# A change to a kernel

A Trainium2 kernel in Tile. Each change is traced through the code before it is run; then its result is given, and at the end why.

## The inputs

From the reference program:

~~~python
D_MODEL = 1024
BATCH = 1
SEQ = 512
DEPTH = 1
CHUNK = 64
QBLK = 128
N_MIXERS = 4
N_MEM = 256
ATT_HEADS = 16
ATT_HD = D_MODEL // ATT_HEADS
ML_HEADS = 4
ML_DK = D_MODEL // 2 // ML_HEADS
ML_DV = D_MODEL // ML_HEADS
GLA_HEADS = 4
GLA_DK = D_MODEL // 2 // GLA_HEADS
GLA_DV = D_MODEL // GLA_HEADS
GLA_RANK = 16
GLA_TAU = 16.0
XA_HEADS = 4
XA_HD = D_MODEL // XA_HEADS
D_FF = 2816
CONV_W = 3
DN_ALPHA = (2.0 * DEPTH) ** 0.25
DN_BETA = (8.0 * DEPTH) ** -0.25
LN_EPS = 1e-5
RMS_EPS = 1e-6
FOX_F_BIAS = 2.0
ML_F_BIAS = 3.0
SB_IN = 3 * D_MODEL
FOX_IN = 3 * D_MODEL + ATT_HEADS
ML_WIDTHS = [ML_HEADS * ML_DK, ML_HEADS * ML_DK, ML_HEADS * ML_DV, ML_HEADS * ML_DV, ML_HEADS, ML_HEADS]
GLA_WIDTHS = [GLA_HEADS * GLA_DK, GLA_HEADS * GLA_DK, GLA_HEADS * GLA_DV, GLA_HEADS * GLA_DV, GLA_RANK]
F32 = jnp.float32
HEAD_A = 64
N_HEADS_A = 8
C_A = N_HEADS_A * HEAD_A
R_DECAY = 64
R_ICLR = 64
R_VRES = 32
GN_EPS = HEAD_A * 1e-5
C_B = 512
C_C = 512
N_POOL_GROUPS = 4
def setup_inputs(seed=0):
    out = dict(first_inputs(seed))
    for name, value in second_inputs(seed + 1).items():
        if name != "x":
            out[name + "_2"] = value
    return out
def setup_inputs(seed=0):
    import zlib
    import numpy as np
    out = dict(_drawn_inputs(seed))
    spreads = {}
    factors = {'ffn_conv_b': 4.148,
     'rwkv_w_up_2': 28.766,
     'rwkv_a0_2': 4.333,
     'rwkv_k_k_2': 13.595,
     'rwkv_gn_b_2': 7.606,
     'rwkv_k_a_2': 2.693}
    for name, (base, spread) in spreads.items():
        noise = np.random.default_rng([zlib.crc32(name.encode()), seed]).standard_normal(out[name].shape)
        drawn = base * np.exp(spread * noise) if base else spread * noise
        out[name] = __import__('jax').numpy.asarray(drawn.astype(out[name].dtype))
    for name, factor in factors.items():
        out[name] = (out[name] * factor).astype(out[name].dtype)
    return out
~~~

## The kernel

This version passes the check below. Parts that the changes do not touch are left out, as marked.

~~~python
import math
from contextlib import ExitStack
import concourse.bass as bass
import concourse.tile as tile
from concourse import mybir
from concourse._compat import with_exitstack
from concourse.masks import make_identity
F32 = mybir.dt.float32
F32R = mybir.dt.float32r
I32 = mybir.dt.int32
AF = mybir.ActivationFunctionType
ALU = mybir.AluOpType
PSUM = bass.MemoryType.PSUM
P = 128
S = 512
D = 1024
KC = D // P
NT = S // P
M = 256
HD = 64
NPAIR = 8
FF = 2816
NF = FF // P
ALPHA = 2.0 ** 0.25
LN_EPS = 1e-5
RMS_EPS = 1e-6
MAGIC = 0x5F3759DF
COLS = {}
# ... lines 29 to 35 left out
GN_EPS = 64e-5
def f32(ap):
    return ap.bitcast(F32)
class Split:
    def __init__(self, hi, lo):
        self.hi, self.lo = hi, lo
@with_exitstack
def model_kernel(ctx: ExitStack, tc: tile.TileContext, a: dict, out: bass.AP, dbg: dict):
    nc = tc.nc
    stop = dbg.get("stop")
    V, G, A, T = nc.vector, nc.gpsimd, nc.scalar, nc.tensor
    ctx.enter_context(tc.manual_schedule())
    const = ctx.enter_context(tc.tile_pool(name="const", bufs=1))
    wp = ctx.enter_context(tc.tile_pool(name="wp", bufs=1))
    big = ctx.enter_context(tc.tile_pool(name="big", bufs=1))
    sm = ctx.enter_context(tc.tile_pool(name="sm", bufs=1))
    psp = ctx.enter_context(tc.tile_pool(name="psp", bufs=1, space=PSUM))
    ALLS = slice(None)
    tok = lambda t: slice(t * P, (t + 1) * P)
# ... lines 55 to 57 left out
    def bank(tag, name, shape=None):
        return psp.tile(shape or [P, S], F32, tag=tag, bufs={"g": 3, "a": 2, "b": 2, "c": 1}[tag], name=name)
    def bigt(name, shape, dt=F32R):
        return big.tile(shape, dt, tag="B", bufs=5, name=name)
    def big_split(name, shape):
        return Split(bigt(name + "h", shape), bigt(name + "l", shape))
    def sub(s, *idx):
        return Split(s.hi[idx], s.lo[idx])
    units = []
# ... lines 67 to 69 left out
    RAW, CONV = 2, 4
    ahead, lo_ring = [3], [V]
    def w_load():
        i = loaded[0]
        if i >= len(units) or i >= conved[0] + RAW:
            return False
        raws[i] = wp.tile([P, 1024], F32, tag="wr", bufs=RAW, name="wr")
        nc.sync.dma_start(raws[i], units[i])
        loaded[0] += 1
        return True
    def w_conv():
# ... lines 81 to 90 left out
        else:
            w = Split(wp.tile([P, 1024], F32R, tag="wh", bufs=CONV, name="wh"),
                      wp.tile([P, 1024], F32R, tag="wl", bufs=CONV, name="wl"))
# ... lines 94 to 101 left out
    def w_take():
        i = taken[0]
        taken[0] += 1
        while i not in ready:
            w_load()
            if not w_conv():
                assert i in ready, "no room for the weights"
        return ready.pop(i)
    def w_done(n=1):
        freed[0] += n
    def pump():
        w_load()
        if conved[0] < taken[0] + ahead[0]:
            w_conv()
        w_load()
    def view(w, k, n):
        return Split(w.hi.rearrange("p (k n) -> p k n", k=k, n=n), w.lo.rearrange("p (k n) -> p k n", k=k, n=n))
    back = []
    clock = [0]
    QUANT = dbg.get("quant", 1700)
    def tick():
        pump()
        for b in list(back):
            if b[1] > 0:
                b[1] -= 1
                continue
            try:
                b[1] = (next(b[0]) or 1) - 1
            except StopIteration:
                back.remove(b)
    def drain():
        while back:
            tick()
    def until(done):
        while not done():
            tick()
    def beside(gen, wait=0):
        back.append([gen, wait])
    def mm(ps, l, r, start, stop):
        T.matmul(ps, l, r, start=start, stop=stop)
        clock[0] += max(r.shape[-1], 256) / 2.4
        if clock[0] >= QUANT:
            clock[0] = 0
            return True
        return False
    def mm3(ps, pairs, start=True, stop=True, ticks=True):
        n = len(pairs)
        for z in range(3):
            for j, (l, r) in enumerate(pairs):
                due = mm(ps, (l.hi, l.hi, l.lo)[z], (r.hi, r.lo, r.hi)[z], start=start and z == 0 and j == 0,
                         stop=stop and z == 2 and j == n - 1)
                if due and ticks:
                    tick()
    def split_from(ps, hi, lo):
        A.copy(hi, ps)
        V.tensor_tensor(lo, ps, f32(hi), ALU.subtract)
    def split_to(x, hi, lo):
        A.copy(hi, x)
        G.tensor_tensor(lo, x, f32(hi), ALU.subtract)
        return Split(hi, lo)
    def gemm_T(ps, w, x, t0=0, t1=S):
        wv = view(w, KC, P)
        mm3(ps, [(sub(wv, ALLS, k), sub(x, ALLS, k, slice(t0, t1))) for k in range(KC)])
    def chunk(x, n=S, tag="g"):
        ps = bank(tag, "ps_chunk")
        gemm_T(ps[:, 0:n], w_take(), x, 0, n)
        w_done()
        return ps
    def chunks_by_halves(tags, x, between):
        pss = [bank(t, "ps_lead") for t in tags]
        ws = [w_take() for _ in tags]
        for h in range(2):
            for c, (ps, w) in enumerate(zip(pss, ws)):
                gemm_T(ps[:, h * 256:(h + 1) * 256], w, x, h * 256, (h + 1) * 256)
                if h == 0:
                    between(c)
                else:
                    w_done()
        return pss
    def rsqrt(v, eps):
        n = v.shape[1]
        new = lambda name: sm.tile([P, n], F32, tag=f"rs{n}", bufs=12, name=name)
        ve, nv, y, t = new("rs_v"), new("rs_n"), new("rs_y"), new("rs_t")
        V.tensor_scalar(ve, v, eps, None, ALU.add)
        V.tensor_scalar(nv, v, eps, -0.5, ALU.add, ALU.mult)
        V.tensor_scalar(y.bitcast(I32), ve.bitcast(I32), -0.5, float(MAGIC), ALU.mult, ALU.add)
        for _ in range(3):
            if n == 1:
                V.scalar_tensor_tensor(t, y, nv, y, ALU.mult, ALU.mult)
            else:
                V.tensor_tensor(t, y, y, ALU.mult)
                V.tensor_tensor(t, t, nv, ALU.mult)
            V.scalar_tensor_tensor(y, t, 1.5, y, ALU.add, ALU.mult)
        return y
    def col(name, j=0, n=1):
        o = COLS[name] + j
        return colp[:, o:o + n]
    def row_param(make, src, name):
        t = make(name, [P, D])
        nc.sync.dma_start(t, src.partition_broadcast(P))
        return t
    parts = [(0, 14), (14, 22)]
    def rows_units(name, *steps):
        for n, cs in steps:
            for c in cs:
                if n:
                    spare_units.add(len(units))
                units.append(a[name][n, c])
    for hp in range(NPAIR):
        qk = [a["w_qk"][hp], a["w_qk"][NPAIR + hp]]
        v = lambda g: [a["w_v"][g, 0], a["w_v"][g, 1]]
        units += qk + v(0) if hp == 0 else qk + v((hp + 1) // 2) if hp % 2 and hp < 7 else qk
    units += [a["w_xk"][c] for c in range(8)]
# ... lines 215 to 217 left out
    rows_units("w_xo", (0, range(3)), (1, range(3)), (0, [3]), (1, [3]))
    for f0, f1 in parts:
        units += [a["w_ff"][j] for c in range(f0, f1) for j in (c, NF + c)]
        if f1 == NF:
            rows_units("w_dn", *[(n, range(f0 // 2, f1 // 2)) for n in range(2)])
        else:
            units += [a["w_dn"][n, c] for n in range(2) for c in range(f0 // 2, f1 // 2)]
    units += [a["w_in"][16]]
    units += [a["w_in"][4 * n + p] for p in (0, 1) for n in range(3)]
    units += [a["w_in"][c + i] for i in range(4) for c in (21, 25, 17, 29)]
    merge_units = lambda n: [u for d in range(0, 8, 2)
                             for u in (a["w_in"][41 + 8 * n + d], a["w_br"][n, d // 2], a["w_in"][42 + 8 * n + d])]
    units += merge_units(1)
# ... lines 231 to 240 left out
    at = at_ctx.enter_context(tc.tile_pool(name="at", bufs=1))
    def att(tag, bufs, name, shape=None, dt=F32):
        return at.tile(shape or [P, S], dt, tag=tag, bufs=bufs, name=name)
    def load_x(k):
        x_raw[k] = att("w", 5, "xr")
        nc.scalar.dma_start(x_raw[k], a["xT"][k])
    def conv_x(k):
        xr = x_raw.pop(k)
        A.copy(xT.hi[:, k], xr)
        V.tensor_tensor(xT.lo[:, k], xr, f32(xT.hi[:, k]), ALU.subtract)
    om = const.tile([P, 17], F32, name="om")
    oka = const.tile([P, 4], F32, name="oka")
    bd1 = const.tile([P, 2, HD], F32, name="bd1")
    tri = const.tile([P, 2, 32], F32, name="tri")
    wup = const.tile([P, 512], F32, name="wup")
    def small_constants():
        V.tensor_scalar(om, col("mu", 0, 17), -1.0, 1.0, ALU.mult, ALU.add)
        V.tensor_scalar(oka, col("k_a", 0, 4), -1.0, 1.0, ALU.mult, ALU.add)
        nc.sync.dma_start(wup[0:64], a["w_up"])
        nc.sync.dma_start(wup[64:128], a["a_up"])
# ... lines 261 to 282 left out
    colp = const.tile([P, a["cols"].shape[1]], F32, name="colp")
    nc.sync.dma_start(colp, a["cols"])
    ident = const.tile([P, P], F32, name="ident")
    make_identity(nc, ident)
    masks = at.tile([P, 3, S], F32, name="masks")
# ... lines 288 to 291 left out
    def gemm_qk():
        ps = chunk(xT)
        r = Split(att("qk", 8, "qkh", dt=F32R), att("qk", 8, "qkl", dt=F32R))
        split_from(ps, r.hi, r.lo)
        return r
    vws = []
    def gemm_v(vs, t):
        if not vws:
            vws.extend(view(w_take(), 4, 256) for _ in range(2))
        ps = bank("g", "ps_v", [P, 2, 2, HD])
        mm3(ps.rearrange("p a b d -> p (a b d)"),
            [(sub(xT, ALLS, k, tok(t)), sub(vws[k // 4], ALLS, k % 4)) for k in range(KC)])
        if t == NT - 1:
            vws.clear()
# ... lines 306 to 310 left out
    def attention(hp, q, k, vs):
        w, wT = {}, {}
        def scores(ps, e, i, o):
            n = (i + 1) * P
            mm3(ps[:, o:o + n], [(sub(q, hrow(e), tok(i)), sub(k, hrow(e), slice(0, n)))], ticks=False)
        def weights_of(pss, m):
            keep = att("keep", 2, "keep")
            n = S // len(pss)
            for j, ps in enumerate(pss):
                A.activation(keep[:, j * n:(j + 1) * n], ps[:, 0:n], AF.Sigmoid, scale=-0.125)
            r = att("r", 2, "r")
            V.tensor_tensor_scan(r[:, ::-1], keep[:, ::-1], masks[:, m, ::-1], 1.0, ALU.mult, ALU.max)
            t = att("w", 5, "w")
            G.tensor_tensor(t[:, 0:S - 1], r[:, 1:S], r[:, 0:S - 1], ALU.subtract)
            zero = {0: t[:, 127:512:384], 1: t[:, 511:512], 2: t[:, 255:512:256]}[m]
            G.memset(zero, 0.0)
            return t
        def group(parts):
            ps = bank("b", "ps_t", [P, 4, P])
            s = Split(att("wth", 5, "wth", dt=F32R), att("wtl", 5, "wtl", dt=F32R))
            for n, (e, i, j) in enumerate(parts):
                src, o = w[e, i]
                T.transpose(ps[:, n], src[:, o + j * P:o + (j + 1) * P], ident)
                wT.setdefault((e, j), (s, n))
            split_from(ps.rearrange("p a b -> p (a b)"), s.hi, s.lo)
        pss = [bank("a", "ps_s") for _ in range(2)]
        for e in range(2):
            scores(pss[e], e, 1, 0)
        t = weights_of(pss, 2)
        w[0, 1], w[1, 1] = (t, 0), (t, 256)
        yield
# ... lines 342 to 352 left out
        def values(e):
            ps = bank("c", "ps_o")
            for j in range(4):
                s, n = wT[e, j]
                wid = (4 - j) * P
                lhs = vs[j][:, hp % 2, 2 * e:2 * e + 2, :].rearrange("p a d -> p (a d)")
                for z, part in enumerate((s.hi, s.lo)):
                    T.matmul(ps[:, j * P:S], lhs, part[:, n * P:n * P + wid],
                             start=(j == 0 and z == 0), stop=(j == 3 and z == 1))
            own, oth = hrow(e), hrow(1 - e)
            A.copy(tmp[own], ps[oth])
            V.tensor_tensor(y[own], ps[own], tmp[own], ALU.add)
        group([(0, i, 0) for i in range(4)])
        group([(0, 1, 1), (0, 2, 1), (0, 3, 1), (0, 3, 3)])
# ... lines 367 to 377 left out
    def load_mem():
        raws = []
        for i in range(4):
            raws.append(att("v", 8, "mr", [P, 2, M]))
            nc.sync.dma_start(raws[i], a["memT"][2 * i:2 * i + 2].rearrange("k p m -> p k m"))
        yield 4
        for i, r in enumerate(raws):
            d = (ALLS, slice(2 * i, 2 * i + 2))
            A.copy(memT.hi[d], r)
            V.tensor_tensor(memT.lo[d], r, f32(memT.hi[d]), ALU.subtract)
            yield
    vs = {0: [], 1: [], 2: [], 3: []}
    for hp in range(NPAIR):
        if hp == 7:
            memT = bigt("memT", [P, 2, KC, M])
            memT = Split(memT[:, 0], memT[:, 1])
            beside(load_mem())
        if hp and hp % 2 == 0:
            for t in (2, 3):
# ... lines 397 to 402 left out
        elif hp % 2 and hp < 7:
            for t in (0, 1):
                gemm_v(vs[(hp + 1) // 2], t)
        drain()
        beside(attention(hp, q, k, vs[hp // 2]))
    small_constants()
    kT = bigt("kT", [P, 2, KC, M])
    kT = Split(kT[:, 0], kT[:, 1])
    hres = bigt("hres", [P, NT, D], F32)
    for t in range(NT):
        nc.sync.dma_start(hres[:, t], a["x"][t])
    for c in range(KC):
        ps = chunk(memT, M)
        split_from(ps[:, 0:M], kT.hi[:, c], kT.lo[:, c])
    drain()
    def dump(tiles):
        for k, t in enumerate(tiles):
            nc.sync.dma_start(out[k], t)
    if stop == "y1":
        for k in range(NPAIR):
            t = att("keep", 2, "dbg")
            V.tensor_tensor(t, f32(yT.hi[:, k]), f32(yT.lo[:, k]), ALU.add)
            nc.sync.dma_start(out[k], t)
        at_ctx.close()
# ... lines 427 to 429 left out
    def half(t, n):
        return hres[:, t, n * 512:(n + 1) * 512]
    def row_stats(t, n):
        if n == 0:
            stats[t] = sm.tile([P, 2, 6], F32, tag="bn", bufs=4, name="bn")
        V.bn_stats(stats[t][:, n], half(t, n))
    def add_residual(ps, t, n, scale=ALPHA):
        if scale is None:
            V.tensor_tensor(half(t, n), half(t, n), ps, ALU.add)
        else:
            V.scalar_tensor_tensor(half(t, n), half(t, n), scale, ps, ALU.mult, ALU.add)
    def moments(t):
        mv = sm.tile([P, 2], F32, tag="mv", bufs=4, name="mv")
        V.bn_aggr(mv, stats[t])
        return mv
    def layer_norm(pool, t, g, b):
        mv = moments(t)
        rs = rsqrt(mv[:, 1:2], LN_EPS)
        tmp = pool.tile([P, D], F32, tag="lnt", bufs=1, name="lnt")
        V.scalar_tensor_tensor(tmp, hres[:, t], mv[:, 0:1], g, ALU.subtract, ALU.mult)
        V.scalar_tensor_tensor(hres[:, t], tmp, rs, b, ALU.mult, ALU.add)
    def to_T(src, hT, t, c, diag=None):
        ps = bank("b", "ps_hT", [P, 4, P])
        for k in range(4):
            s = src[:, (4 * c + k) * P:(4 * c + k + 1) * P]
            if diag is None:
                T.transpose(ps[:, k], s, ident)
            else:
                T.matmul(ps[:, k], s, diag, start=True, stop=True)
        d = (ALLS, slice(4 * c, 4 * c + 4), tok(t))
        split_from(ps, hT.hi[d], hT.lo[d])
    PLAN = [((0, 1), 0, 0, 8), ((0,), 1, 0, 8), ((1,), 1, 0, 8)] + [((t,), n, 0, 8) for t in (2, 3) for n in range(2)]
    def gemm_rows(x, finish, room, plan=PLAN):
        spare.extend(room)
        ahead[0] = 4
        ws = {}
        pss = {}
        for step in plan:
            if callable(step):
                step()
                continue
            ts, n, k0, k1 = step
            for k in range(k0, k1):
                if (n, k // 2) not in ws:
                    ws[n, k // 2] = view(w_take(), 2, 512)
                for t in ts:
                    if k == 0:
                        pss[t, n] = bank("g", "ps_rows")
                    mm3(pss[t, n], [(sub(x(k), ALLS, tok(t)), sub(ws[n, k // 2], ALLS, k % 2))], start=k == 0, stop=k == 7)
                if k % 2 and n == 0 and ts[-1] == 3:
                    w_done()
            if len(ws) == 8:
                lo_ring[0] = G
            if k1 == 8:
                for t in ts:
                    finish(t, n, pss.pop((t, n)))
        ahead[0], lo_ring[0] = 3, V
    def spare_in(h, l):
        h, l = (x.rearrange("p a b -> p (a b)").rearrange("p (u n) -> p u n", n=1024) for x in (h, l))
        return [Split(h[:, i], l[:, i]) for i in range(4)]
    turned = set()
    def turn(src, hT, t, diag=None):
        for c in range(2):
            to_T(src, hT(), t, c, diag)
            if c == 0:
                yield
        turned.add(t)
    xa_ctx = ExitStack()
    xa = xa_ctx.enter_context(tc.tile_pool(name="xa", bufs=1))
    def four(name, shape, dt=F32):
        return xa.tile(shape, dt, tag="four", bufs=2, name=name)
    ln_g, ln_b = row_param(four, a["ln_g"][0], "ln_g"), row_param(four, a["ln_b"][0], "ln_b")
    xa_big = lambda name: xa.tile([P, KC, S], F32R, tag="hT", bufs=2, name=name)
    hT = Split(xa_big("h1Th"), xa_big("h1Tl"))
    def finish_norm(pool, gb, hT):
        def finish(t, n, ps):
            add_residual(ps, t, n)
            row_stats(t, n)
            if n == 1:
                layer_norm(pool, t, *gb)
                beside(turn(hres[:, t], hT, t), 4)
        return finish
    def eight(name, shape):
        return xa.tile(shape, F32R, tag="eight", bufs=2, name=name)
    gemm_rows(lambda k: sub(yT, ALLS, k), finish_norm(xa, (ln_g, ln_b), lambda: hT),
              spare_in(eight("wxh", [P, 8, 512]), eight("wxl", [P, 8, 512])))
    vm = eight("vm", [P, 2, 2, D])
    vm = Split(vm[:, 0], vm[:, 1])
    for n in range(2):
        ws = [view(w_take(), 2, 512) for _ in range(4)]
        pss = [bank(t, "ps_v2") for t in ("gg", "gc")[n]]
        for k in range(KC):
            for m in range(2):
                mm3(pss[m], [(sub(memT, ALLS, k, tok(m)), sub(ws[k // 2], ALLS, k % 2))], start=k == 0, stop=k == KC - 1)
            if k % 2:
                w_done()
        for m in range(2):
            d = (ALLS, m, slice(n * 512, (n + 1) * 512))
            split_from(pss[m], vm.hi[d], vm.lo[d])
    if stop == "h1":
        dump([hres[:, t] for t in range(NT)])
# ... lines 531 to 534 left out
    def memory_head(h):
        pT = Split(four("pTh", [P, 2, S], F32R), four("pTl", [P, 2, S], F32R))
        prs = []
        for t0 in (0, 2):
            ps = bank("a", "ps_z", [P, 2, M])
            for u in range(2):
                mm3(ps[:, u], [(sub(qT, ALLS, 2 * h + c, tok(t0 + u)), sub(kT, ALLS, 2 * h + c)) for c in range(2)],
                    ticks=False)
            mx, nm, sums, ri = (sm.tile([P, 2], F32, tag=n, bufs=4, name=n) for n in ("mx", "nm", "sums", "ri"))
            V.reduce_max(mx, ps, mybir.AxisListType.X)
            V.tensor_scalar(nm, mx, -1.0 / 16, None, ALU.mult)
            e = xa.tile([P, 2, M], F32, tag="e", bufs=2, name="e")
# ... lines 547 to 553 left out
        for t0, pr in zip((0, 2), prs):
            ps = bank("b", "ps_pT", [P, 2, 2, P])
            for u in range(2):
                for m in range(2):
                    T.transpose(ps[:, m, u], pr[:, u, m * P:(m + 1) * P], ident)
            d = (ALLS, ALLS, slice(t0 * P, (t0 + 2) * P))
            split_from(ps.rearrange("p m u t -> p m (u t)"), pT.hi[d], pT.lo[d])
            yield
        for c in range(2):
            ps = bank("ca"[c], "ps_o2")
            o = h * 256 + c * P
            mm3(ps, [(sub(vm, ALLS, m, slice(o, o + P)), sub(pT, ALLS, m)) for m in range(2)], ticks=False)
            split_from(ps, oT[2 * h + c].hi, oT[2 * h + c].lo)
    for i, t in enumerate((bigt("oT0", [P, 4, 2, S]), eight("oT1", [P, 4, 2, S]))):
        for c in range(4):
            oT[4 * i + c] = Split(t[:, c, 0], t[:, c, 1])
    def in_turn(gens, n):
        for i in range(n):
            while len(gens) == i:
                yield
            yield from gens[i]
            yield
    heads = []
    until(lambda: len(turned) == NT)
    turned.clear()
    for c in range(KC):
        ps = chunk(hT)
        split_from(ps, qT.hi[:, c], qT.lo[:, c])
        if c % 2:
            heads.append(memory_head(c // 2))
            if c == 1:
                beside(in_turn(heads, 4))
    gb = []
    def after_heads():
        drain()
        gb.extend(row_param(four, a[n][1], n) for n in ("ln_g", "ln_b"))
    room = spare_in(xa_big("wxh"), xa_big("wxl"))
    h2 = {}
    def h2T():
        if not h2:
            h2["t"] = big_split("h2T", [P, KC, S])
        return h2["t"]
    gemm_rows(lambda k: oT[k], finish_norm(xa, gb, h2T), room,
              [((0, 1), 0, 0, 6), ((0,), 1, 0, 6), after_heads, ((0, 1), 0, 6, 8), ((0,), 1, 6, 8)] + PLAN[2:])
    hT = h2T()
    if stop == "h2":
        dump([hres[:, t] for t in range(NT)])
        xa_ctx.close()
        return
    xa_ctx.close()
    ff_ctx = ExitStack()
    ff = ff_ctx.enter_context(tc.tile_pool(name="ff", bufs=1))
    ff_row = lambda n, s: ff.tile(s, F32, name=n)
    ln_g, ln_b = (row_param(ff_row, a[n][2], n) for n in ("ln_g", "ln_b"))
    pre = row_param(ff_row, a["pre_w"][0], "pre")
    dram = ctx.enter_context(tc.tile_pool(name="dram", bufs=1, space=bass.MemoryType.DRAM))
    x2 = dram.tile([NT, P, D], F32, name="x2")
    h3 = {}
    def h3T():
        if not h3:
            h3["t"] = big_split("h3T", [P, KC, S])
        return h3["t"]
    gv = {}
    gv_big = {}
    def conv(j, ps):
        cw = lambda r: col(f"ffw{r}", j)
        c = ff.tile([P, S], F32, tag="c", bufs=3, name="c")
        A.activation(c, ps, AF.Identity, scale=cw(2), bias=col("ffb", j))
        for r in (1, 0):
            V.scalar_tensor_tensor(c[:, 2 - r:S], ps[:, 0:S - 2 + r], cw(r), c[:, 2 - r:S], ALU.mult, ALU.add)
        return c
    def gated(f, cg, cv):
        A.activation(cg, cg, AF.Gelu_apprx_tanh)
        G.tensor_tensor(cv, cg, cv, ALU.mult)
        if f < 8:
            if f % 4 == 0:
                gv_big[f // 4] = bigt("gvb", [P, 4, 2, S])
            g = gv_big[f // 4][:, f % 4]
        else:
            g = ff.tile([P, 2, S], F32R, tag="gv", bufs=8, name="gv")
        gv[f] = split_to(cv, g[:, 0], g[:, 1])
    def halves_ready(c):
        if c == 3:
            until(lambda: len(turned) == NT)
    until(lambda: {0, 1} <= turned)
    lead = chunks_by_halves("ggga", hT, halves_ready)
    turned.clear()
    for pi, (f0, f1) in enumerate(parts):
        for f in range(f0, f1):
            cs = []
            for isv in range(2):
                ps = lead.pop(0) if lead else chunk(hT)
                cs.append(conv(f + NF * isv, ps))
            gated(f, *cs)
        last = pi == 1
        def finish_down(t, n, ps):
            add_residual(ps, t, n, None if last else ALPHA)
            if last:
                row_stats(t, n)
                if n == 1:
                    layer_norm(ff, t, ln_g, ln_b)
                    if stop != "x2":
                        beside(second_in(t, *second_norm(t)), 4)
        def second_norm(t):
            nc.sync.dma_start(x2[t], hres[:, t])
            sq = ff.tile([P, D], F32, tag="sq", bufs=1, name="sq")
            ms = sm.tile([P, 1], F32, tag="ms", bufs=4, name="ms")
            A.activation(sq, hres[:, t], AF.Square, accum_out=ms)
            hp = ff.tile([P, D], F32, tag="hp", bufs=2, name="hp")
            G.tensor_tensor(hp, hres[:, t], pre, ALU.mult)
            return ms, hp
        def second_in(t, ms, hp):
            ms2 = sm.tile([P, 1], F32, tag="ms2", bufs=4, name="ms2")
            V.tensor_scalar(ms2, ms, 1.0 / D, None, ALU.mult)
            nx = rsqrt(ms2, RMS_EPS)
            diag = ff.tile([P, P], F32, tag="diag", bufs=2, name="diag")
            V.tensor_scalar(diag, ident, nx, None, ALU.mult)
            yield 2
            yield from turn(hp, h3T, t, diag)
        if last:
            gemm_rows(lambda k: gv[f0 + k], finish_down, spare_in(bigt("wxh", [P, 8, 512]), bigt("wxl", [P, 8, 512])))
        else:
            for n in range(2):
                pss = [bank(t, "ps_d") for t in ("aabb" if n == 0 else "gggc")]
                for f in range(f0, f1):
                    if (f - f0) % 2 == 0:
                        w = view(w_take(), 2, 512)
                    for t in range(NT):
                        mm3(pss[t], [(sub(gv[f], ALLS, tok(t)), sub(w, ALLS, (f - f0) % 2))], start=f == f0, stop=f == f1 - 1)
                    if (f - f0) % 2:
                        w_done()
                for t in range(NT):
                    finish_down(t, n, pss[t])
    if stop == "x2":
        dump([hres[:, t] for t in range(NT)])
        ff_ctx.close()
        return
    until(lambda: {0, 1} <= turned)
    hT = h3T()
    lead = chunks_by_halves("ggga", hT, halves_ready)
    drain()
    ff_ctx.close()
    b2 = ctx.enter_context(tc.tile_pool(name="b2", bufs=1))
    def slot(name, shape=None, dt=F32):
        return b2.tile(shape or [P, S], dt, tag="p", bufs=26, name=name)
    def temp(name, shape=None, dt=F32):
        return b2.tile(shape or [P, S], dt, tag="e", bufs=4, name=name)
    def quad(name, shape, dt=F32):
        return b2.tile(shape, dt, tag="q4", bufs=3, name=name)
    reset = b2.tile([P, 16, 32], F32, name="reset")
    G.memset(reset, 1.0)
    G.memset(reset[:, :, 0:1], 0.0)
    def proj_in():
        return lead.pop(0) if lead else chunk(hT)
    def shifted(j, name, make):
        ps = proj_in()
        s = make(name)
        A.activation(s, ps, AF.Identity, scale=om[:, j:j + 1])
        V.scalar_tensor_tensor(s[:, 1:S], ps[:, 0:S - 1], col("mu", j), s[:, 1:S], ALU.mult, ALU.add)
        return s
    def silu(x, name, ps=False):
        sg = temp(name + "_s")
        A.activation(sg, x, AF.Sigmoid)
        (V if ps else G).tensor_tensor(sg, x, sg, ALU.mult)
        return sg
    NB2 = 2
    misc = bigt("misc", [P, 16, 2, P], F32)
    ar = misc[:, 0:8].rearrange("p (q z h) e d -> p q z (h e d)", q=2, z=2)
    u = misc[:, 8:12]
    st = [misc[:, 12 + z] for z in range(2)]
    dk = misc[:, 14]
    wa = b2.tile([P, S], F32, name="wa")
    pc = b2.tile([P, NB2, 16, 1], F32, name="pc")
    rkv, bvs, keep = {}, {}, {}
    def rwkv_pair(p, ab):
        r, k, v = rkv.pop(p)
        q = p % NB2
        sg, ai = slot("sg"), slot("ai")
        for z, (o, b) in enumerate(((sg, "w0"), (ai, "a0"))):
            ps = bank("b", "ps_wa")
            T.matmul(ps, wup[hrow(z), tok(p)], wa[hrow(z)], start=True, stop=True)
            A.activation(o, ps, AF.Sigmoid, bias=col(b, p))
        sq = slot("sq")
        A.activation(sq, k, AF.Square, scale=col("k_k", p))
        cs = slot("cs")
        V.tensor_tensor_scan(cs, reset.rearrange("p c t -> p (c t)"), sg, 0.0, ALU.mult, ALU.add)
        yield 2
        ps = bank("b", "ps_ss")
        for t in range(NT):
            T.matmul(ps[:, 2 * t:2 * t + 2], sq[:, tok(t)], bd1[:, :, 0], start=True, stop=True)
        ss = sm.tile([P, 8], F32, tag="ss", bufs=2, name="ss")
        V.tensor_scalar(ss, ps[:, 0:8], 1e-24, None, ALU.max)
        ri = rsqrt(ss, 0.0)
        rb = slot("rb", [P, 8, HD])
        A.copy(rb, ri.unsqueeze(2).to_broadcast([P, 8, HD]))
        km = slot("km")
        A.activation(km, ai, AF.Identity, scale=col("k_a", p), bias=oka[:, p:p + 1])
        G.tensor_tensor(km, k, km, ALU.mult)
        dec = b2.tile([P, 16, 33], F32, tag="dec", bufs=1, name="dec")
        G.memset(dec[:, :, 0:1], 1.0)
        A.activation(dec[:, :, 1:33], c3(cs), AF.Exp, scale=-C0)
        inv = slot("inv")
        A.activation(inv, cs, AF.Exp, scale=C0)
        yield 2
        ps = bank("b", "ps_ri")
        for t in range(NT):
            T.transpose(ps[:, tok(t)], rb[:, 2 * t:2 * t + 2].rearrange("p a b -> p (a b)"), ident)
        kk = slot("kk")
        V.scalar_tensor_tensor(kk, k, col("k_k", p), ps, ALU.mult, ALU.mult)
        rk = slot("rk")
        V.scalar_tensor_tensor(rk, r, col("r_k", p), km, ALU.mult, ALU.mult)
        G.tensor_copy(pc[:, q], dec[:, :, 32:33])
        V.tensor_tensor(c3(ar[:, q, 0]), c3(kk), dec[:, :, 0:32], ALU.mult)
        G.tensor_tensor(c3(ar[:, q, 1]), c3(r), dec[:, :, 1:33], ALU.mult)
        yield 2
        ps = bank("b", "ps_rk")
        T.matmul(ps, bd1.rearrange("p a b -> p (a b)"), rk, start=True, stop=True)
        bv = slot("bv")
        V.tensor_tensor(bv, ps, v, ALU.mult)
        bvs[p] = bv
        bt, kt = slot("bt"), slot("kt")
        V.scalar_tensor_tensor(bt, kk, -1.0, ai, ALU.mult, ALU.mult)
        V.tensor_tensor(bt, bt, inv, ALU.mult)
        G.tensor_tensor(kt, km, inv, ALU.mult)
        last = pc[:, q].to_broadcast([P, 16, 32])
        bh, kh = slot("bh"), slot("kh")
        V.tensor_tensor(c3(bh), c3(bt), last, ALU.mult)
        G.tensor_tensor(c3(kh), c3(kt), last, ALU.mult)
        yield 2
        toks = []
        def tokens(n, src):
            ps = bank("b", "ps_tok", [P, 4, P])
            for t in range(NT):
                T.transpose(ps[:, t], src[:, tok(t)], ident)
            o = slot(f"tok{n}", [P, NT, P])
            A.copy(o, ps)
            toks.append(o)
        aa, arr = slot("aa", [P, 2, 2, NT, 32]), slot("arr", [P, 2, 2, NT, 32])
        for e in range(2):
            tokens(e, (ar[:, q, 0], v)[e])
# ... lines 794 to 813 left out
    def rwkv_steps(b):
        pairs = (2 * b, 2 * b + 1)
        ab = quad("ab", [64, 32, 32])
        for p in pairs:
            while p not in rkv:
                yield
            yield from rwkv_pair(p, ab)
        xt = quad("xt", [64, 32, 32])
        G.memset(xt, 0.0)
        G.memset(xt.rearrange("p j i -> p (j i)")[:, 0::33], 1.0)
        yield
        for j in range(31):
            n = 31 - j
            tm = b2.tile([64, 256], F32, tag="tm", bufs=1, name="tm")[:, 0:(j + 1) * n].rearrange("p (c i) -> p c i", i=n)
            V.tensor_tensor(tm, ab[:, j:j + 1, j + 1:32].to_broadcast([64, j + 1, n]),
                            xt[:, 0:j + 1, j:j + 1].to_broadcast([64, j + 1, n]), ALU.mult)
            V.tensor_tensor(xt[:, 0:j + 1, j + 1:32], xt[:, 0:j + 1, j + 1:32], tm, ALU.add)
            if j % 3 == 2:
                yield
# ... lines 833 to 838 left out
        def chunk_values(p):
            (at_, vt, bht, kht), aa, arr = keep[p]
            ps = bank("b", "ps_av", [P, NT, 2, HD])
            for t in range(NT):
                for e in range(2):
                    for c in range(4):
                        T.matmul(ps[rows(c), t, e], aa[rows(c), e, 1, t], vt[rows(c), t, hrow(e)], start=True, stop=True)
            avs[p] = slot("av", [P, NT, P])
            A.copy(avs[p], ps.rearrange("p t e d -> p t (e d)"))
        def chunk_solve(p, n):
            src = keep[p][0][0] if n == 0 else avs.pop(p)
            ps = bank("b", "ps_wu", [P, NT, 2, HD])
            for t in range(NT):
# ... lines 852 to 855 left out
            if n == 0:
                w1s[p] = slot("w1", [P, NT, P])
                A.copy(w1s[p], ps)
            else:
                V.tensor_copy(u[:, :, p % NB2], ps)
        def chunk_turn(p):
            w1t[p] = slot("w1t")
            ps = bank("b", "ps_w1t")
            for t in range(NT):
                T.transpose(ps[:, tok(t)], w1s[p][:, t], ident)
            A.copy(w1t[p], ps)
            del w1s[p]
# ... lines 868 to 879 left out
        def outputs(g):
            t, c = divmod(g, 4)
            s0 = st[g % 2]
            for q, p in enumerate(pairs):
                (at_, vt, bht, kht), aa, arr = keep[p]
                T.matmul(y[rows(c), q], ar[:, q, 1, 32 * g:32 * g + 32], s0[:, q], start=True, stop=False)
                for e in range(2):
                    T.matmul(y[rows(c), q, hrow(e)], arr[rows(c), e, 0, t], u[rows(c), t, q, hrow(e)],
                             start=False, stop=False)
                    T.matmul(y[rows(c), q, hrow(e)], arr[rows(c), e, 1, t], vt[rows(c), t, hrow(e)],
                             start=False, stop=e == 1)
        for g in range(16):
            t, c = divmod(g, 4)
            s0, s1 = st[g % 2], st[1 - g % 2]
            if g:
                ps = bank("a", "ps_u", [P, NB2, P])
                for q, p in enumerate(pairs):
                    T.matmul(ps[rows(c), q], w1t[p][:, 32 * g:32 * g + 32], s0[:, q], start=True, stop=True)
                V.tensor_tensor(u[rows(c), t], ps[rows(c)], u[rows(c), t], ALU.add)
                G.tensor_tensor(dk, s0, pc[:, :, g].to_broadcast([P, NB2, P]), ALU.mult)
                yield
            if g < 15:
                ps = bank("a", "ps_st", [P, NB2, HD])
                for q, p in enumerate(pairs):
                    (at_, vt, bht, kht), aa, arr = keep[p]
                    for e in range(2):
                        T.matmul(ps[hrow(e), q], kht[rows(c), t, hrow(e)], vt[rows(c), t, hrow(e)], start=True, stop=False)
                        T.matmul(ps[hrow(e), q], bht[rows(c), t, hrow(e)], u[rows(c), t, q, hrow(e)], start=False, stop=True)
                for e in range(2):
                    d = s1[hrow(e), :, hrow(e)]
                    if g:
                        V.tensor_tensor(d, ps[hrow(e)], dk[hrow(e), :, hrow(e)], ALU.add)
                    else:
                        V.tensor_copy(d, ps[hrow(e)])
            if c == 0:
                y = bank("c", "ps_y", [P, NB2, P])
            outputs(g)
            yield
            if c < 3:
                continue
            mv = sm.tile([P, 4, 2], F32, tag="gmv", bufs=2, name="gmv")
            for i in range(4):
                bs = sm.tile([P, 6], F32, tag="gbs", bufs=4, name="gbs")
                V.bn_stats(bs, y[:, i // 2, hrow(i % 2)])
                V.bn_aggr(mv[:, i], bs)
            yt = u[:, t].rearrange("p q (e d) -> p (q e) d", e=2)
            V.tensor_tensor(yt, y.rearrange("p q (e d) -> p (q e) d", e=2), mv[:, :, 0:1].to_broadcast([P, 4, HD]),
                            ALU.subtract)
            va = sm.tile([P, 4], F32, tag="gva", bufs=2, name="gva")
            V.tensor_copy(va, mv[:, :, 1])
            ri = rsqrt(va, GN_EPS)
            G.tensor_tensor(yt, yt, ri.unsqueeze(2).to_broadcast([P, 4, HD]), ALU.mult)
        yield
        for q, p in enumerate(pairs):
            ps = bank("b", "ps_yT")
            for t in range(NT):
                T.transpose(ps[:, tok(t)], u[:, t, q], ident)
            V.scalar_tensor_tensor(bvs[p], ps, col("gn_w", p), bvs[p], ALU.mult, ALU.add)
            yield
    ycur = {}
    def new_y(name):
        ycur["t"] = bigt(name, [P, 2, 4, S])
    def y_split(i, x):
        split_to(x, ycur["t"][:, 0, i], ycur["t"][:, 1, i])
    def rwkv_out(p):
        z = shifted(12 + p, "z", temp)
        zs = silu(z, "z")
        o = temp("yo")
        V.scalar_tensor_tensor(o, bvs[p], col("gn_b", p), zs, ALU.add, ALU.mult)
        ya[p] = split_to(o, slot("yah", dt=F32R), slot("yal", dt=F32R))
    def short_conv(i):
        ps = proj_in()
        cu = temp("cu")
        A.copy(cu, ps)
        ps = proj_in()
        V.tensor_tensor(cu, ps, cu, ALU.mult)
        y = temp("cy")
        A.activation(y, cu, AF.Identity, scale=col("cw2", i))
        for r in (1, 0):
            V.scalar_tensor_tensor(y[:, 2 - r:S], cu[:, 0:S - 2 + r], col(f"cw{r}", i), y[:, 2 - r:S], ALU.mult, ALU.add)
        ps = proj_in()
        V.tensor_tensor(y, ps, y, ALU.mult)
        zs = silu(proj_in(), "cz", ps=True)
        G.tensor_tensor(y, y, zs, ALU.mult)
        y_split(i, y)
    def pool(i, pw):
        win = 2 << i
        ps = proj_in()
        x = temp("pu")
        A.copy(x, ps)
        s = x
        w = 1
        while w < win:
            s2 = temp("ps2")
            G.tensor_tensor(s2[:, w:S], s[:, w:S], s[:, 0:S - w], ALU.add)
            V.tensor_copy(s2[:, 0:w], s[:, 0:w])
            s, w = s2, 2 * w
        V.scalar_tensor_tensor(s[:, win - 1:S], s[:, win - 1:S], 1.0 / win, x[:, win - 1:S], ALU.mult, ALU.subtract)
        V.tensor_tensor(s[:, 0:win - 1], s[:, 0:win - 1], col("inv", 0, win - 1), ALU.mult)
        V.tensor_tensor(s[:, 0:win - 1], s[:, 0:win - 1], x[:, 0:win - 1], ALU.subtract)
        h = split_to(s, temp("plh", dt=F32R), temp("pll", dt=F32R))
        zs = silu(proj_in(), "pz", ps=True)
        ps = bank("g", "ps_mix")
        mm3(ps, [(sub(pw, ALLS, i), h)])
        V.scalar_tensor_tensor(zs, ps, col("pool_scale", i), zs, ALU.mult, ALU.mult)
        y_split(i, zs)
    def merge(n):
        if "t" not in mT:
            mT["t"] = bigt("merged", [P, KC, S], F32)
        merged = mT["t"]
        y = [sub(Split(ycur["t"][:, 0], ycur["t"][:, 1]), ALLS, i) for i in range(4)] if n else ya
        for d in range(KC):
            ps = proj_in()
            g = temp("gate")
            A.activation(g, ps, AF.Sigmoid)
            if d % 2 == 0:
                w = w_take()
            wv = Split(*[x.rearrange("p (c k n) -> p c k n", c=2, k=4) for x in (w.hi, w.lo)])
            ps = bank("g", "ps_br")
            mm3(ps, [(sub(wv, ALLS, d % 2, k), y[k]) for k in range(4)])
            if d % 2:
                w_done()
            if n == 1:
                V.tensor_tensor(merged[:, d], ps, g, ALU.mult)
            else:
                V.tensor_tensor(g, ps, g, ALU.mult)
                G.tensor_tensor(merged[:, d], merged[:, d], g, ALU.add)
            if n == 0:
                fin(d)
    mT = {}
    ya = [None] * 4
    ps = proj_in()
    A.activation(wa, ps, AF.Identity, scale=om[:, 16:17])
    V.scalar_tensor_tensor(wa[:, 1:S], ps[:, 0:S - 1], col("mu", 16), wa[:, 1:S], ALU.mult, ALU.add)
    A.activation(wa[0:64], wa[0:64], AF.Tanh)
    def rwkv_in(b):
        drain()
        beside(rwkv_steps(b))
        for p in (2 * b, 2 * b + 1):
            rkv[p] = tuple(shifted(4 * n + p, "rkv"[n], slot) for n in range(3))
    rwkv_in(0)
    new_y("yb")
    for i in range(4):
        short_conv(i)
    merge(1)
    rwkv_in(1)
    pw_raw = temp("pw_raw", [P, 4, P])
    nc.sync.dma_start(pw_raw, a["pool_w"].rearrange("g c d -> c g d"))
    pw = quad("pw", [P, 2, 4, P], F32R)
    pw = split_to(pw_raw, pw[:, 0], pw[:, 1])
    new_y("yp")
    for i in range(4):
        pool(i, pw)
    merge(2)
    drain()
    for p in range(4):
        rwkv_out(p)
    if stop == "ya":
        for p in range(4):
            t = slot("dbg")
            V.tensor_tensor(t, f32(ya[p].hi), f32(ya[p].lo), ALU.add)
            nc.sync.dma_start(out[p], t)
        return
    mg = {}
    def fin(d):
        if not mg:
            mg["s"] = big_split("mg", [P, KC, S])
        A.copy(mg["s"].hi[:, d], mT["t"][:, d])
        G.tensor_tensor(mg["s"].lo[:, d], mT["t"][:, d], f32(mg["s"].hi[:, d]), ALU.subtract)
    post = quad("post", [P, D])
    nc.sync.dma_start(post, a["post_w"][0].partition_broadcast(P))
    merge(0)
    xr = bigt("xr", [P, NT, D], F32)
    for t in range(NT):
        nc.sync.dma_start(xr[:, t], x2[t])
    oh = [slot(f"oh{t}") for t in range(NT)]
    def finish_out(t, n, ps):
        if n == 0:
            stats[t] = sm.tile([P, 2, 6], F32, tag="bn", bufs=4, name="bn")
            A.copy(oh[t], ps)
        V.bn_stats(stats[t][:, n], ps)
        if n == 0:
            return
        mv = moments(t)
        ms = sm.tile([P, 1], F32, tag="ms", bufs=4, name="ms")
        V.scalar_tensor_tensor(ms, mv[:, 0:1], mv[:, 0:1], mv[:, 1:2], ALU.mult, ALU.add)
        rs = rsqrt(ms, RMS_EPS)
        for z, src in ((0, oh[t]), (1, ps)):
            cs = slice(512 * z, 512 * z + 512)
            f = temp("fin")
            V.scalar_tensor_tensor(f, src, rs, post[:, cs], ALU.mult, ALU.mult)
            (V if z else G).tensor_tensor(f, f, xr[:, t, cs], ALU.add)
            nc.sync.dma_start(out[0, tok(t), cs], f)
    gemm_rows(lambda k: sub(mg["s"], ALLS, k), finish_out, spare_in(bigt("wxh", [P, 8, 512]), bigt("wxl", [P, 8, 512])))
def pack(inputs):
    import numpy as np
    i = {k: np.asarray(v) for k, v in inputs.items()}
    r = {}
    def cols(w):
        k, n = w.shape
        return w.reshape(k // P, P, n // P, P).transpose(2, 1, 0, 3).reshape(n // P, P, k)
    def rows(w, n, kc):
        k, m = w.shape
        return w.reshape(k // (P * kc), kc, P, m // n, n).transpose(3, 0, 2, 1, 4).reshape(m // n, k // (P * kc), P, kc * n)
    def tok(x):
        return x.T.reshape(x.shape[1] // P, P, x.shape[0])
    x, mem = i["x"][0], i["mem"][0]
    r["xT"] = tok(x)
    r["x"] = x.reshape(NT, P, D)
    r["memT"] = tok(mem)
    sb = i["sb_win"][0]
    r["w_qk"] = cols(sb[:, :2 * D])
# ... lines 1092 to 1098 left out
    r["w_dn"] = rows(i["ffn_down"][0], 512, 2)
    s = lambda n: i[n + "_2"][0]
    cw = s("conv_w")
    vecs = [i["ffn_conv"][0, 0, 0], i["ffn_conv"][0, 1, 0], i["ffn_conv"][0, 2, 0], i["ffn_conv_b"][0],
# ... lines 1103 to 1117 left out
def build(nc, arrays, out_shape, dbg):
    args = {n: nc.dram_tensor(f"in_{n}_dram", v.shape, mybir.dt.from_np(v.dtype), kind="ExternalInput").ap()
            for n, v in arrays.items()}
    out = nc.dram_tensor("out_0_dram", out_shape, F32, kind="ExternalOutput").ap()
    with tile.TileContext(nc) as tc:
        model_kernel(tc, args, out, dbg)
def kernel(**inputs):
    import concourse.bacc as _bacc
    from concourse.bass_utils import run_bass_kernel_spmd as _run
    nc = _bacc.Bacc("TRN2", target_bir_lowering=False, num_devices=1)
    arrays = pack(inputs)
    build(nc, arrays, (1, S, D), {})
    r = _run(nc, [{f"in_{n}_dram": v for n, v in arrays.items()}], core_ids=[0])
    return r.results[0]["out_0_dram"]
~~~

## The check

Each version is built for the chip and then run in the instruction-level simulator with its race detector on. The run must end, and the outputs must be finite and agree with the reference within bounds. A version can fail by a data race, a semaphore race, a deadlock, NaN or inf, wrong values, a read of memory that it has not written, or a refusal by the build. The simulator fills memory that was never written with NaN and refuses most reads of bytes that still belong to an earlier tile. Tile gives a tile its slot at its first write; tiles of one tag take their slots in the order in which the code first writes them, while other ready work may be reordered; a deadlock over slots is found when the kernel is built.

## Change 1, to the kernel above

~~~diff
--- before.py
+++ after.py
@@ -625,6 +625,7 @@
     def gated(f, cg, cv):
         A.activation(cg, cg, AF.Gelu_apprx_tanh)
         G.tensor_tensor(cv, cg, cv, ALU.mult)
+        yield 2
         if f < 8:
             if f % 4 == 0:
                 gv_big[f // 4] = bigt("gvb", [P, 4, 2, S])
@@ -644,8 +645,11 @@
             for isv in range(2):
                 ps = lead.pop(0) if lead else chunk(hT)
                 cs.append(conv(f + NF * isv, ps))
-            gated(f, *cs)
+            beside(gated(f, *cs))
         last = pi == 1
+        def gated_of(f):
+            until(lambda: f in gv)
+            return gv[f]
         def finish_down(t, n, ps):
             add_residual(ps, t, n, None if last else ALPHA)
             if last:
@@ -671,7 +675,7 @@
             yield 2
             yield from turn(hp, h3T, t, diag)
         if last:
-            gemm_rows(lambda k: gv[f0 + k], finish_down, spare_in(bigt("wxh", [P, 8, 512]), bigt("wxl", [P, 8, 512])))
+            gemm_rows(lambda k: gated_of(f0 + k), finish_down, spare_in(bigt("wxh", [P, 8, 512]), bigt("wxl", [P, 8, 512])))
         else:
             for n in range(2):
                 pss = [bank(t, "ps_d") for t in ("aabb" if n == 0 else "gggc")]
@@ -679,7 +683,7 @@
                     if (f - f0) % 2 == 0:
                         w = view(w_take(), 2, 512)
                     for t in range(NT):
-                        mm3(pss[t], [(sub(gv[f], ALLS, tok(t)), sub(w, ALLS, (f - f0) % 2))], start=f == f0, stop=f == f1 - 1)
+                        mm3(pss[t], [(sub(gated_of(f), ALLS, tok(t)), sub(w, ALLS, (f - f0) % 2))], start=f == f0, stop=f == f1 - 1)
                     if (f - f0) % 2:
                         w_done()
                 for t in range(NT):
@@ -711,8 +715,8 @@
         A.activation(s, ps, AF.Identity, scale=om[:, j:j + 1])
         V.scalar_tensor_tensor(s[:, 1:S], ps[:, 0:S - 1], col("mu", j), s[:, 1:S], ALU.mult, ALU.add)
         return s
-    def silu(x, name, ps=False):
-        sg = temp(name + "_s")
+    def silu(x, name, ps=False, make=temp):
+        sg = make(name + "_s")
         A.activation(sg, x, AF.Sigmoid)
         (V if ps else G).tensor_tensor(sg, x, sg, ALU.mult)
         return sg
@@ -936,16 +940,14 @@
                 T.transpose(ps[:, tok(t)], u[:, t, q], ident)
             V.scalar_tensor_tensor(bvs[p], ps, col("gn_w", p), bvs[p], ALU.mult, ALU.add)
             yield
-    ycur = {}
+    ycur, zss = {}, {}
     def new_y(name):
         ycur["t"] = bigt(name, [P, 2, 4, S])
     def y_split(i, x):
         split_to(x, ycur["t"][:, 0, i], ycur["t"][:, 1, i])
     def rwkv_out(p):
-        z = shifted(12 + p, "z", temp)
-        zs = silu(z, "z")
         o = temp("yo")
-        V.scalar_tensor_tensor(o, bvs[p], col("gn_b", p), zs, ALU.add, ALU.mult)
+        V.scalar_tensor_tensor(o, bvs[p], col("gn_b", p), zss.pop(p), ALU.add, ALU.mult)
         ya[p] = split_to(o, slot("yah", dt=F32R), slot("yal", dt=F32R))
     def short_conv(i):
         ps = proj_in()
@@ -1012,11 +1014,13 @@
     A.activation(wa, ps, AF.Identity, scale=om[:, 16:17])
     V.scalar_tensor_tensor(wa[:, 1:S], ps[:, 0:S - 1], col("mu", 16), wa[:, 1:S], ALU.mult, ALU.add)
     A.activation(wa[0:64], wa[0:64], AF.Tanh)
+    def rwkv_all():
+        for b in range(2):
+            yield from rwkv_steps(b)
     def rwkv_in(b):
-        drain()
-        beside(rwkv_steps(b))
         for p in (2 * b, 2 * b + 1):
             rkv[p] = tuple(shifted(4 * n + p, "rkv"[n], slot) for n in range(3))
+    beside(rwkv_all())
     rwkv_in(0)
     new_y("yb")
     for i in range(4):
@@ -1031,6 +1035,9 @@
     for i in range(4):
         pool(i, pw)
     merge(2)
+    for p in range(4):
+        z = shifted(12 + p, "z", temp)
+        zss[p] = silu(z, "z", make=slot)
     drain()
     for p in range(4):
         rwkv_out(p)
~~~

### Trace

1. The hunks, in the diff's order.
 - `gated` gains `yield 2` between its multiply and its split. It touches tag "c" (`bufs=3`, [P, S] F32), tag "gv" (8) and `gvb`.
 - The call becomes `beside(gated(f, *cs))`, so none of its body is issued at the call. `gated_of(f)` ticks until `f in gv`.
 - Both down-projection readers go through `gated_of`.
 - `silu` gains `make`; `zss` is new; `rwkv_out` pops from it.
 - `rwkv_in` loses `drain()`. `rwkv_all` chains both `rwkv_steps`, and one `beside` starts it.
 - After `merge(2)`, four z chunks come before `drain()`, and their silu outputs sit in `slot` (tag "p", 26).

2. How a generator advances. `beside` appends `[gen, 0]`. Only `tick` calls `next`, and ticks come from `mm3` when `clock` reaches 1700, from `until` and from `drain`. The first tick issues `A.activation(cg, cg, AF.Gelu_apprx_tanh)` and the `G.tensor_tensor`, then sets `b[1] = 1`. The second tick counts down. The third runs `split_to` and sets `gv[f]`.

3. A middle trip, f=5. `chunk(hT)` issues 3 x 8 = 24 matmuls of width 512, each adding 512/2.4 = 213.3. Eight of them make 1706.7, which passes 1700, and the clock returns to 0. A chunk therefore gives exactly three ticks, whatever its phase.
 After `beside(gated(4, ...))`, the gate chunk of f=5 runs all three stages of `gated(4)`. Both "c" tiles of f=4 then have their last accesses issued before `conv` asks for the next one. Three slots suffice on this trip.

4. The first trips differ: `ps = lead.pop(0) if lead else chunk(hT)`. `lead` comes from `chunks_by_halves("ggga", ...)` and holds four banks. The units for `w_ff` run `(c, NF + c)`, so these are gate 0, value 0, gate 1 and value 1.
 For f=0 and f=1 no chunk is called. `conv` issues only `A.activation` and two `V.scalar_tensor_tensor`; it has no `mm3` and no tick. Nothing from `gated(0)` can be issued between the two trips.

5. Slots of "c" by hand.
 - f=0: `conv` writes c1 (gate 0) and c2 (value 0). `beside(gated(0))` issues nothing.
 - f=1: `conv` writes c3 (gate 1), filling the third slot.
 - f=1: `conv` asks for c4 (value 1), whose first write is `A.activation(c, ps, AF.Identity, ...)`.
 Can any of c1 to c3 be free? c1 is still to be read and written by the Gelu of `gated(0)`, and read by its multiply. c2 is still to be multiplied and split. c3 awaits `gated(1)`. All three have later accesses, and the earliest tick comes in the gate chunk of f=2, after c4's activation.

6. Could the Gelu on c1 go ahead of c4's write? Both are ScalarE instructions, and the kernel enters `tc.manual_schedule()`, so the issue order is the code's order. The Trainium skill's page on PSUM states that the ScalarE queue is strict FIFO. The activation into c4 waits for a slot, the slot waits for the Gelu and multiply on c1, and the Gelu stands behind the activation. That is a cycle.
 Before the change, `gated(0)` was issued in full between c2 and c3. c1's last access then preceded c4, and the cycle did not exist.

7. Does `gated_of` help? It is first called after the f loop of the part, far past c4. It closes the readers of `gv[f]` against a missing key, because `until` ticks until the generator has filled it. It does not touch the lead trips.

8. Order of `gvb` and `gv`. Generators are queued in f order with equal delays, so f=4 sets `gv_big[1]` before f=5 uses it. Part 1 needs "gv" for f=8..13 (six), and part 2 needs eight more. The reads of the first six are issued in the down-projection before part 2 begins, so this tag has room.

9. Tag "p" without the drain. If `rwkv_steps(0)` were in its chunk phase at `rwkv_in(1)`, the visible holdings are two pairs of at, vt, bht, kht, aa, arr and bv (14), six r/k/v tiles, and at most two each of w1, av and w1t: 26 even with none released. When z is written, a late `rwkv_steps(1)` visibly holds four bv and ten of arr, vt, bht, kht and w1t; with four z that is 18. Lines of `rwkv_pair` and `rwkv_steps` are left out, so their further slots cannot be counted. No shortage shows.

10. Order of the rwkv work. `rwkv_all` finishes batch 0 before batch 1, so `ar`, `u`, `st` and `pc` keep their order. `while p not in rkv: yield` waits for `rwkv_in(1)`, which comes before the final `drain()`. The z chunks still take units after `merge(2)` and before `merge(0)`, the same weight order. Each `zss[p]` is written before its `pop`, and its operands are SBUF for GpSimd, which is legal.

11. Weighing. The second half of the diff holds in the printed lines. The first half puts four live "c" tiles into three slots on the f=1 lead trip, with the freeing instruction behind the waiting one on ScalarE. This depends on no timing, since no tick can fall between those trips. The expected result is a slot deadlock found at build time, at the value `conv` of f=1. The remaining doubt is whether the scheduler may move the Gelu ahead despite the manual schedule.

Verdict before the run: it deadlocks (chance of passing: 5 in 100).

### Result

The version deadlocked.

~~~text
DeadlockException: Deadlock detected!
Tile c_4419 (needed by I-4420, InstActivation from kernel.py::621) is waiting for a slot of tag 'c' (without tag= or offset=, a tile's tag is its name) of pool 'ff' (bufs=3); all of that tag's slots are held by c_4407, c_4411, c_4415.
Tile wr_4432 (needed by I-4433, InstDMACopy from kernel.py::77) is waiting for a slot of tag 'wr' (without tag= or offset=, a tile's tag is its name) of pool 'wp' (bufs=2); all of that tag's slots are held by wr_4359, wr_4397.
If the tiles on a line above must be live at the same time, raise bufs= for their tag or give some of them another tag.
  line 1136, in kernel: build(nc, arrays, (1, S, D), {})
  line 1129, in build: with tile.TileContext(nc) as tc:
~~~

## Trying a fix

Steps 4 to 6 found this. The refused c_4419 (I-4420, the activation at kernel.py::621) is the value tile of f=1; c_4407, c_4411 and c_4415 are gate 0, value 0 and gate 1, holding bufs=3. The wr_4432 line belongs to the weight loads. A repair must issue `gated(0)` before f=1's convolutions, without undoing the deferral or adding a slot.

~~~diff
--- before.py
+++ after.py
@@ -647,4 +647,6 @@
                 cs.append(conv(f + NF * isv, ps))
             beside(gated(f, *cs))
+            if lead:
+                until(lambda: f in gv)
         last = pi == 1
         def gated_of(f):
~~~

After f=0, `lead` still holds two banks, so `until` issues all of `gated(0)` before f=1 and frees two slots. After f=1, the gate chunk's 24 matmuls give three ticks, enough for each later trip. No space is added. The remaining risk is in the second half: `rwkv_in(1)` takes six tag "p" tiles beside an unfinished batch 0, with left-out lines uncounted. The visible total just fits 26. Chance of passing: 81 in 100.

The patched version passed the check.

The run confirms that finishing `gated(0)` early suffices; it was not run on a chip. The patch cures the fault and gives up one deferral, that of `gated(0)`. "A repair must issue `gated(0)` before f=1's convolutions, without undoing the deferral or adding a slot" is false: before f=1's value convolution is enough, and by the count a fourth "c" slot would also break the cycle if the pool has room for it, since the gate chunk of f=2 then issues the rest of both generators; that was not run. The code shows no second place to mend.

## Why change 1 failed

The rule that decides the case is in the message: tiles of one tag that must be live together need that many slots. An instruction that frees a slot must not stand behind the one that waits for it.

In the passing kernel `gated(f, *cs)` ran at once, so f=0 had issued its last accesses before f=1 asked for slots.

On a chip. The build stops while the instructions are being ordered, so no program exists and nothing reaches a chip.

The trace in hindsight. The forecast was right, and steps 4 to 6 decided it. Step 6 leans on ScalarE's FIFO queue, a rule about the engine, while the stop came at build; the code order under manual scheduling carries the point. The result settles the doubt left in step 11: the Gelu was not moved ahead. Step 9 rested partly on left-out lines of `rwkv_pair` and `rwkv_steps`; the patched version keeps that half of the change, and the check finds no shortage there. The trace did not foresee the second waiting tile, wr_4432, likely a consequence of the first.

To carry over. When a body that finishes with pooled tiles is deferred to a ticked generator, count the live tiles of its tag over trips in which no tick can occur, such as those fed from precomputed banks, and compare that count with `bufs`.
